# A change to a kernel

A Trainium2 kernel in Tile for eight cores. Each change is traced through the code before it is run; then its result is given, and at the end why.

## The inputs

From the reference program:

~~~python
D_MODEL = 2048
BATCH = 1
SEQ = 512
DEPTH = 1
CHUNK = 64
N_META = 16
FRONT_PAD = CHUNK - N_META
Q_BLOCK = 128
EPS = 1e-6
RET_WIDTH = D_MODEL // 2
RET_DV = 128
RET_HEADS = RET_WIDTH // RET_DV
RET_DK = 128
RET_QK = RET_HEADS * RET_DK
DIFF_WIDTH = D_MODEL // 2
DIFF_DH = 64
DIFF_DV = 2 * DIFF_DH
DIFF_HEADS = DIFF_WIDTH // DIFF_DV
DIFF_QK = DIFF_HEADS * 2 * DIFF_DH
MIX_WIDTH = RET_WIDTH + DIFF_WIDTH
IN_SIZES = [RET_QK, RET_QK, RET_WIDTH, RET_WIDTH, DIFF_QK, DIFF_QK, DIFF_WIDTH, DIFF_WIDTH]
IN_WIDTH = sum(IN_SIZES)
kernel_name = 'hymba_retention_diffattn_chunk_causal'
_drawn_inputs = setup_float32
def setup_float32(seed: int = 0) -> dict:
    key = jax.random.key(0)
    ks = jax.random.split(key, 13)
    f32 = jnp.float32
    return {
        'x': jax.random.normal(ks[0], (BATCH, SEQ, D_MODEL), f32),
        'meta_tokens': jax.random.normal(ks[1], (N_META, D_MODEL), f32),
        'norm_g': 1.0 + 0.01 * jax.random.normal(ks[2], (DEPTH, D_MODEL), f32),
        'w_in': jax.random.normal(ks[3], (DEPTH, D_MODEL, IN_WIDTH), f32) * D_MODEL ** -0.5,
        'w_out': jax.random.normal(ks[4], (DEPTH, MIX_WIDTH, D_MODEL), f32) * MIX_WIDTH ** -0.5,
        'ret_norm_g': 1.0 + 0.01 * jax.random.normal(ks[5], (DEPTH, RET_WIDTH), f32),
        'diff_norm_g': 1.0 + 0.01 * jax.random.normal(ks[6], (DEPTH, DIFF_WIDTH), f32),
        'lambda_q1': 0.1 * jax.random.normal(ks[7], (DEPTH, DIFF_DH), f32),
        'lambda_k1': 0.1 * jax.random.normal(ks[8], (DEPTH, DIFF_DH), f32),
        'lambda_q2': 0.1 * jax.random.normal(ks[9], (DEPTH, DIFF_DH), f32),
        'lambda_k2': 0.1 * jax.random.normal(ks[10], (DEPTH, DIFF_DH), f32),
        'final_norm_g': 1.0 + 0.01 * jax.random.normal(ks[11], (D_MODEL,), f32),
    }
def setup_float32(seed=0):
    import zlib
    import numpy as np
    out = dict(_drawn_inputs(seed))
    spreads = {}
    factors = {'norm_g': 5.747,
     'ret_norm_g': 55.812,
     'diff_norm_g': 64.0,
     'lambda_q1': 26.864,
     'lambda_k1': 41.952,
     'lambda_q2': 28.925,
     'lambda_k2': 43.862,
     'final_norm_g': 33.7}
    for name, (base, spread) in spreads.items():
        noise = np.random.default_rng([zlib.crc32(name.encode()), seed]).standard_normal(out[name].shape)
        drawn = base * np.exp(spread * noise) if base else spread * noise
        out[name] = __import__('jax').numpy.asarray(drawn.astype(out[name].dtype))
    for name, factor in factors.items():
        out[name] = (out[name] * factor).astype(out[name].dtype)
    return out
def setup_inputs():
    return {k: jnp.asarray(v).astype(jnp.bfloat16) for k, v in setup_float32(0).items()}
~~~

## The kernel

This version passes the check below.

~~~python
import numpy as np
import ml_dtypes
import concourse.bass as bass
from concourse import mybir
BF = mybir.dt.bfloat16
U16 = mybir.dt.uint16
F32 = mybir.dt.float32
ACT = mybir.ActivationFunctionType
ALU = mybir.AluOpType
AX = mybir.AxisListType
D = 2048
KT = 16
NM = 16
EPS = 1e-6
LAM_INIT = 0.8 - 0.6 * float(np.exp(-0.3 * 0))
NEG = -1e30
OCLIP = 2.0**66
OVER = 2.0**108
LMAX = 88.7
LAMCLIP = 2.0**115
def input_shard_spec():
    return {
        "x": (None, ("core_a", "core_b", "hbm"), None),
        "w_out": (None, None, ("core_a", "core_b", "hbm")),
        "ret_norm_g": (None, ("core_a", "core_b", "hbm")),
        "diff_norm_g": (None, ("core_a", "core_b", "hbm")),
        "final_norm_g": (("core_a", "core_b", "hbm"),),
    }
def _tables():
    bf = ml_dtypes.bfloat16
    p = np.arange(128)
    tab = np.zeros((8, 128, 1152), np.float32)
    lin = np.zeros((8, 2, 528), np.float32)
    pos = 48 + np.arange(528)
    for h in range(8):
        s8 = 2.0 ** (2 - h)
        t, s = p[:, None], p[None, :]
        c = np.where(s > t, -2.0 * s8 * (s - t), 0.0)
        c = np.where((t < 64) & (s >= 64), NEG, c)
        tab[h, :, :128] = c
        lg = np.log(np.float32(1.0 - 2.0 ** (-5.0 - h)))
        s, tt = p[:, None], np.arange(512)[None, :]
        dec = np.exp(lg * np.abs(tt - s)) * 128.0**-0.5
        dec = np.where((s >= 64) & (tt < 64), 0.0, dec)
        tab[h, :, 128:640] = dec
        tab[h, :NM, 640:] = np.exp(lg * ((64 + np.arange(512))[None, :] - (48 + np.arange(NM))[:, None])) * 128.0**-0.5
        lin[h, 0] = s8 * 64 * (pos // 64)
        lin[h, 1] = s8 * (pos % 64)
    return tab.astype(bf), lin.astype(bf)
def kernel(tc, ins, outs):
    nc = tc.nc
    out = outs[0]
    x, w_in, w_out = ins["x"], ins["w_in"], ins["w_out"]
    tab_np, lin_np = _tables()
    tab_d = nc.inline_tensor(tab_np, name="tab_const")
    lin_d = nc.inline_tensor(lin_np, name="lin_const")
    def after(inst, other, why):
        tc.add_manual_dep(inst.ins, other.ins.name, mybir.DependencyInfo(mybir.DependencyClass.Sync, mybir.DependencyReason.DATA), reason=why)
    pid = nc.sync.partition_id()
    with (
        tc.sbuf_pool(name="const", bufs=1) as cp,
        tc.sbuf_pool(name="work", bufs=3) as wk,
        tc.psum_pool(name="ptr", bufs=2) as ptr,
        tc.psum_pool(name="ppp", bufs=3) as ppp,
        tc.psum_pool(name="pat", bufs=3) as pat,
        tc.manual_schedule(),
    ):
        def psT(shape, nm):
            return ptr.tile(shape, BF, name=nm, tag="tr")
        def psP(shape, nm):
            return ppp.tile(shape, F32, name=nm, tag="pp")
        def psA(shape, nm):
            return pat.tile(shape, F32, name=nm, tag="at")
        xl = cp.tile([80, D], BF, name="xl")
        gv = cp.tile([18, 128], BF, name="gv")
        ws = {g: cp.tile([128, KT, 128], BF, name=f"w_{g}") for g in ("rq", "rk", "dq", "dk")}
        wv = cp.tile([128, KT, 256], BF, name="wv")
        wg = cp.tile([128, KT, 256], BF, name="wg")
        wo = cp.tile([128, KT, 256], BF, name="wo")
        tab = cp.tile([128, 1152], BF, name="tab")
        xs = cp.tile([64, 8, 256], BF, name="xs")
        sel1 = cp.tile([64, 128], BF, name="sel1")
        gfin = cp.tile([128, 256], BF, name="gfin")
        lqk = cp.tile([1, 4, 64], BF, name="lqk")
        qd0 = cp.tile([128, 512], BF, name="qd0")
        qd1 = cp.tile([128, 512], BF, name="qd1")
        kd0 = cp.tile([128, 528], BF, name="kd0")
        kd1 = cp.tile([128, 528], BF, name="kd1")
        xq = [cp.tile([128, 4, 528], BF, name=f"xq{q}") for q in range(4)]
        mineq = [cp.tile([128, 4, 64], BF, name=f"mineq{q}") for q in range(4)]
        rbc = cp.tile([128, 528], F32, name="rbc")
        rsend = cp.tile([128, 64], F32, name="rsend")
        ev = [cp.tile([128, 8, 2, 128], BF, name=f"ev{i}") for i in range(4)]
        mine = [cp.tile([128, 2, 128], BF, name=f"mine{i}") for i in range(4)]
        fin = [cp.tile([128, 8, 258], U16, name=f"fin{i}") for i in range(4)]
        pay = [cp.tile([128, 258], U16, name=f"pay{i}") for i in range(4)]
        def wload(dst, sec, k0=0, k1=KT):
            src = w_in[0, k0 * 128:k1 * 128, bass.ds(pid * 128 + sec * 1024, 128)].rearrange("(k p) c -> p k c", p=128)
            return nc.sync.dma_start(out=dst, in_=src)
        nc.scalar.dma_start(out=xl[0:64, 0:1024], in_=x[0, :, 0:1024])
        nc.scalar.dma_start(out=xl[64:80, :], in_=ins["meta_tokens"][:, :])
        nc.scalar.dma_start(out=gv[0:16, :], in_=ins["norm_g"][0, :].rearrange("(k p) -> k p", p=128))
        nc.scalar.dma_start(out=xl[0:64, 1024:2048], in_=x[0, :, 1024:2048])
        wload(ws["dq"][:], 4)
        wload(ws["dk"][:, 0:8, :], 5, 0, 8)
        nc.scalar.dma_start(out=gv[16:17, :], in_=ins["ret_norm_g"][:, :])
        nc.scalar.dma_start(out=gv[17:18, :], in_=ins["diff_norm_g"][:, :])
        nc.scalar.preload_act_table(ACT.Exp)
        idf = cp.tile([128, 128], F32, name="idf")
        idb = cp.tile([128, 128], BF, name="idb")
        onesf = cp.tile([128, 128], F32, name="onesf")
        avg = cp.tile([128, 1], F32, name="avg")
        mhalf = cp.tile([128, 2], F32, name="mhalf")
        vmT = cp.tile([128, 2, 128], BF, name="vmT")
        nc.gpsimd.memset(idf[:], 0.0)
        nc.gpsimd.affine_select(out=idf[:], in_=idf[:], compare_op=ALU.not_equal, fill=1.0, base=0, pattern=[[-1, 128]], channel_multiplier=1)
        nc.gpsimd.memset(vmT[:], 0.0)
        nc.vector.memset(mhalf[:], -0.5)
        nc.vector.tensor_copy(out=idb[:], in_=idf[:])
        nc.vector.memset(onesf[:], 1.0)
        nc.vector.memset(avg[:], 1.0 / 128)
        nc.vector.memset(sel1[:], 0.0)
        nc.vector.tensor_copy(out=sel1[:, 64:128], in_=idb[0:64, 0:64])
        nc.vector.memset(qd0[64:128, :], 1.0)
        nc.vector.memset(kd1[0:64, :], 0.0)
        nc.vector.memset(qd1[0:64, :], 0.0)
        nc.vector.memset(qd1[0:2, :], 1.0)
        groups = [list(range(8))]
        with tc.collective(replica_groups=groups, shared_outs=[t[:] for t in xq + ev + fin + [rbc, xs]], sems=14) as cc:
            gT = cp.tile([128, 18], F32, name="gT")
            ssq = cp.tile([80, 1], F32, name="ssq")
            rs = cp.tile([80, 1], F32, name="rs")
            junk = cp.tile([80, D], BF, name="junk")
            dgx = cp.tile([80, 80], F32, name="dgx")
            pg = psT([128, 16], "pg")
            nc.tensor.transpose(pg[:], gv[0:16, :], idb[0:16, 0:16])
            nc.vector.tensor_copy(out=gT[:, 0:16], in_=pg[:])
            nc.scalar.activation(out=junk[:], in_=xl[:], func=ACT.Square, accum_out=ssq[:])
            evq = []
            pts = []
            for q in range(4):
                if q % 2 == 0:
                    pt = psT([128, 8, 80], "pt")
                    pts.append(pt)
                o = 4 * (q % 2)
                for kk in range(4):
                    k = 4 * q + kk
                    nc.tensor.transpose(pt[:, o + kk, :], xl[:, k * 128:(k + 1) * 128], idb[0:80, 0:80])
                gb = gT[:, 4 * q:4 * q + 4].unsqueeze(2).to_broadcast([128, 4, 64])
                evq.append(nc.vector.tensor_tensor(out=mineq[q][:], in0=pt[:, o:o + 4, 0:64], in1=gb, op=ALU.mult))
                inc = cc.remote_dma_broadcast_einops(xq[q][:, :, 16:528], mineq[q][:], remote_sem=cc.sems[q], repeat="R p k t -> S p k (R t)")
                cc.wait_inc(cc.sems[q], inc, acquire=[xq[q][:, :, 16:528]])
            nc.gpsimd.tensor_scalar(out=rs[:], in0=ssq[:], scalar1=1.0 / D, scalar2=EPS, op0=ALU.mult, op1=ALU.add)
            nc.gpsimd.tensor_tensor(out=rs[:], in0=rs[:], in1=mhalf[0:80, 0:1], op=ALU.pow)
            for q in range(4):
                gm = gT[:, 4 * q:4 * q + 4].unsqueeze(2).to_broadcast([128, 4, 16])
                nc.vector.tensor_tensor(out=xq[q][:, :, 0:16], in0=pts[q // 2][:, 4 * (q % 2):4 * (q % 2) + 4, 64:80], in1=gm, op=ALU.mult)
            nc.vector.tensor_scalar(out=dgx[:], in0=idf[0:80, 0:80], scalar1=rs[:], scalar2=None, op0=ALU.mult)
            pr = psA([128, 80], "pr")
            nc.tensor.matmul(pr[:], lhsT=onesf[0:80, :], rhs=dgx[:], start=True, stop=True)
            nc.vector.tensor_copy(out=rsend[:], in_=pr[:, 0:64])
            nc.vector.tensor_copy(out=rbc[:, 0:16], in_=pr[:, 64:80])
            inc = cc.remote_dma_broadcast_einops(rbc[:, 16:528], rsend[:], remote_sem=cc.sems[4], repeat="R p t -> S p (R t)")
            cc.wait_inc(cc.sems[4], inc, acquire=[rbc[:, 16:528]])
            pg2 = psT([128, 18], "pg2")
            nc.tensor.transpose(pg2[:], gv[0:18, :], idb[0:18, 0:18])
            nc.vector.tensor_scalar(out=gT[:, 16:17], in0=pg2[:, 16:17], scalar1=0.5, scalar2=None, op0=ALU.mult)
            nc.vector.tensor_scalar(out=gT[:, 17:18], in0=pg2[:, 17:18], scalar1=0.5 * (1.0 - LAM_INIT), scalar2=None, op0=ALU.mult)
            after(wload(ws["dk"][:, 8:16, :], 5, 8, 16), evq[0], "between the x quarters")
            for j, nm in enumerate(("lambda_q1", "lambda_k1", "lambda_q2", "lambda_k2")):
                nc.sync.dma_start(out=lqk[:, j, :], in_=ins[nm][:, :])
            nc.sync.dma_start(out=kd0[64:66, :], in_=lin_d[bass.ds(pid, 1), :, :].rearrange("o p f -> (o p) f"))
            nc.sync.dma_start(out=kd1[0:2, :], in_=lin_d[bass.ds(pid, 1), :, :].rearrange("o p f -> (o p) f"))
            after(wload(ws["rk"][:, 0:8, :], 1, 0, 8), evq[3], "behind the x exchange")
            wload(ws["rk"][:, 8:16, :], 1, 8, 16)
            nc.sync.dma_start(out=tab[:], in_=tab_d[bass.ds(pid, 1), :, :].rearrange("o p f -> (o p) f"))
            wload(ws["rq"][:], 0)
            wload(wv[:, :, 0:128], 2)
            wload(wv[:, :, 128:256], 6)
            wload(wg[:, :, 0:128], 3)
            wload(wg[:, :, 128:256], 7)
            nc.sync.dma_start(out=wo[:], in_=w_out[0].rearrange("(k p) c -> p k c", p=128))
            nc.sync.dma_start(out=gfin[:], in_=ins["final_norm_g"].rearrange("(o c) -> o c", o=1).to_broadcast([128, 256]))
            rqT = cp.tile([128, 512], BF, name="rqT")
            rkT = cp.tile([128, 528], BF, name="rkT")
            def xcol(k, a, n):
                return xq[k // 4][:, k % 4, a:a + n]
            QSPAN = ((16, 256), (272, 256))
            KSPAN = ((0, 272), (272, 256))
            def proj_T(ps, w, span, k0, k1):
                a, n = span
                for k in range(k0, k1):
                    nc.tensor.matmul(ps[:, 0:n], lhsT=w[:, k, :], rhs=xcol(k, a, n), start=k == 0, stop=k == KT - 1)
            def evac(dst, ps, p0, p1, span, c0):
                a, n = span
                nc.vector.tensor_tensor(out=dst[p0:p1, c0:c0 + n], in0=ps[p0:p1, 0:n], in1=rbc[p0:p1, a:a + n], op=ALU.mult)
            acc = [psP([128, 512], "pj") for _ in range(3)] + [psA([128, 512], "pj")]
            plan = [("dq", QSPAN[0]), ("dk", KSPAN[0]), ("dk", KSPAN[1]), ("dq", QSPAN[1])]
            order = {0: (0, 3, 1, 2), 1: (0, 3, 1, 2), 2: (0, 3, 1, 2), 3: (0, 1, 2, 3)}
            for q in range(4):
                for m in order[q]:
                    proj_T(acc[m], ws[plan[m][0]], plan[m][1], 4 * q, 4 * q + 4)
            AT = {}
            ST = {}
            nlam = cp.tile([128, 1], F32, name="nlam")
            def scores(i, c):
                nk = 16 + 128 * (i + 1)
                pieces = [(0, nk)] if nk <= 512 else [(0, 272), (272, nk)]
                npc = len(pieces)
                if c == 0:
                    l = wk.tile([128, 2, 2], F32, name="l", tag="l", bufs=4)
                    ST[i] = (l, [], npc)
                l, P, _ = ST[i]
                q, k, kp = (qd0, kd0, 66) if c == 0 else (qd1, kd1, 128)
                mx = wk.tile([128, 2], F32, name="mx", tag="mx", bufs=4)
                bias = wk.tile([128, 1], F32, name="bias", tag="bias", bufs=4)
                Pt = wk.tile([128, 528], BF, name=f"P{c}", tag=f"P{c}", bufs=3)
                pss = []
                for j, (a, b) in enumerate(pieces):
                    ps = psA([128, 512], "sc")
                    last = b == nk
                    nc.tensor.matmul(ps[:, 0:b - a], lhsT=q[0:kp, 128 * i:128 * i + 128], rhs=k[0:kp, a:b], start=True, stop=not last)
                    if last:
                        nc.tensor.matmul(ps[:, b - a - 128:b - a], lhsT=idb[:], rhs=tab[:, 0:128], start=False, stop=True)
                    nc.vector.tensor_reduce(out=mx[:, j:j + 1], in_=ps[:, 0:b - a], axis=AX.X, op=ALU.max)
                    pss.append(ps)
                if npc == 2:
                    nc.vector.tensor_scalar(out=bias[:], in0=mx[:, 0:1], scalar1=mx[:, 1:2], scalar2=-0.125, op0=ALU.max, op1=ALU.mult)
                else:
                    nc.vector.tensor_scalar(out=bias[:], in0=mx[:, 0:1], scalar1=-0.125, scalar2=None, op0=ALU.mult)
                for j, (a, b) in enumerate(pieces):
                    nc.scalar.activation(out=Pt[:, a:b], in_=pss[j][:, 0:b - a], func=ACT.Exp, scale=0.125, bias=bias[:], accum_out=l[:, c, j:j + 1])
                P.append(Pt)
            def combine(i):
                l, P, npc = ST[i]
                r = wk.tile([128, 2], F32, name="r", tag="r", bufs=4)
                if npc == 2:
                    nc.vector.tensor_tensor(out=r[:], in0=l[:, :, 0], in1=l[:, :, 1], op=ALU.add)
                    nc.vector.reciprocal(out=r[:], in_=r[:])
                else:
                    nc.vector.reciprocal(out=r[:], in_=l[:, :, 0])
                dg0 = wk.tile([128, 128], BF, name="dg0", tag="dg0", bufs=2)
                dg1 = wk.tile([128, 128], BF, name="dg1", tag="dg1", bufs=2)
                nc.vector.tensor_scalar(out=dg0[:], in0=idb[:], scalar1=r[:, 0:1], scalar2=None, op0=ALU.mult)
                nc.vector.tensor_scalar(out=dg1[:], in0=idb[:], scalar1=r[:, 1:2], scalar2=nlam[:], op0=ALU.mult, op1=ALU.mult)
                at = cp.tile([128, 128 * (i + 2)], BF, name=f"at{i}")
                blocks = [0] + [16 + 128 * j for j in range(i + 1)]
                for g0 in range(0, len(blocks), 4):
                    grp = blocks[g0:g0 + 4]
                    pt = psA([128, 512], "pat")
                    for m, a in enumerate(grp):
                        nc.tensor.matmul(pt[:, 128 * m:128 * m + 128], lhsT=P[0][:, a:a + 128], rhs=dg0[:], start=True, stop=False)
                        nc.tensor.matmul(pt[:, 128 * m:128 * m + 128], lhsT=P[1][:, a:a + 128], rhs=dg1[:], start=False, stop=True)
                    n = 128 * len(grp)
                    nc.scalar.copy(out=at[:, 128 * g0:128 * g0 + n], in_=pt[:, 0:n])
                AT[i] = at
            rcol = cp.tile([128, 4], F32, name="rcol")
            def lam_and_cols():
                ljunk = cp.tile([1, 64], F32, name="ljunk")
                lsum = cp.tile([1, 2], F32, name="lsum")
                lexp = cp.tile([1, 2], F32, name="lexp")
                lneg = cp.tile([1, 1], F32, name="lneg")
                for j in range(2):
                    nc.vector.scalar_tensor_tensor(out=ljunk[:], in0=lqk[:, 2 * j, :], scalar=1.0, in1=lqk[:, 2 * j + 1, :], op0=ALU.mult, op1=ALU.mult, accum_out=lsum[:, j:j + 1])
                nc.vector.tensor_scalar_min(out=lsum[:], in0=lsum[:], scalar1=LMAX)
                nc.scalar.activation(out=lexp[:], in_=lsum[:], func=ACT.Exp)
                nc.vector.scalar_tensor_tensor(out=lneg[:], in0=lexp[:, 1:2], scalar=-LAM_INIT, in1=lexp[:, 0:1], op0=ALU.add, op1=ALU.subtract)
                nc.vector.tensor_scalar(out=lneg[:], in0=lneg[:], scalar1=LAMCLIP, scalar2=-LAMCLIP, op0=ALU.min, op1=ALU.max)
                pc = psA([128, 5], "pc")
                nc.tensor.matmul(pc[:, 0:1], lhsT=onesf[0:1, :], rhs=lneg[:], start=True, stop=True)
                for i in range(4):
                    nc.tensor.matmul(pc[:, 1 + i:2 + i], lhsT=rbc[:, 16 + 128 * i:144 + 128 * i], rhs=avg[:], start=True, stop=True)
                nc.vector.tensor_copy(out=nlam[:], in_=pc[:, 0:1])
                nc.vector.tensor_copy(out=rcol[:], in_=pc[:, 1:5])
            evac(qd0, acc[0], 0, 64, QSPAN[0], 0)
            evac(kd0, acc[1], 0, 64, KSPAN[0], 0)
            evac(qd1, acc[0], 64, 128, QSPAN[0], 0)
            evac(kd1, acc[1], 64, 128, KSPAN[0], 0)
            pk = [psP([128, 512], "pk") for _ in range(2)]
            scores(0, 0)
            scores(0, 1)
            for h in range(2):
                proj_T(pk[h], ws["rk"], KSPAN[h], 0, 8)
            inc = cc.remote_dma_broadcast_einops(xs[:], xl[0:64, :].rearrange("p (s f) -> p s f", s=8), remote_sem=cc.sems[13], rearrange="R p S f -> S p R f")
            cc.wait_inc(cc.sems[13], inc, acquire=[xs[:]])
            evac(qd0, acc[3], 0, 64, QSPAN[1], 256)
            evac(qd1, acc[3], 64, 128, QSPAN[1], 256)
            lam_and_cols()
            evac(kd0, acc[2], 0, 64, KSPAN[1], 272)
            evac(kd1, acc[2], 64, 128, KSPAN[1], 272)
            scores(1, 0)
            scores(1, 1)
            for h in range(2):
                proj_T(pk[h], ws["rk"], KSPAN[h], 8, 16)
                evac(rkT, pk[h], 0, 128, KSPAN[h], KSPAN[h][0])
            combine(0)
            scores(2, 0)
            scores(2, 1)
            pq = psP([128, 512], "pq")
            proj_T(pq, ws["rq"], QSPAN[0], 0, 16)
            evac(rqT, pq, 0, 128, QSPAN[0], 0)
            combine(1)
            scores(3, 0)
            pq = psP([128, 512], "pq")
            proj_T(pq, ws["rq"], QSPAN[1], 0, 16)
            evac(rqT, pq, 0, 128, QSPAN[1], 256)
            combine(2)
            scores(3, 1)
            V = {}
            vm = cp.tile([128, 256], BF, name="vm")
            def values(i):
                ps = psP([128, 512], "pv")
                for k in range(KT):
                    nc.tensor.matmul(ps[:, 0:256], lhsT=xcol(k, 16 + 128 * i, 128), rhs=wv[:, k, :], start=k == 0, stop=k == KT - 1)
                v = cp.tile([128, 256], BF, name=f"v{i}")
                nc.scalar.activation(out=v[:], in_=ps[:, 0:256], func=ACT.Copy, scale=rcol[:, i:i + 1])
                V[i] = v
            values(0)
            psm = psP([128, 2, 16], "pvm")
            for h in range(2):
                for k in range(KT):
                    nc.tensor.matmul(psm[:, h, :], lhsT=wv[:, k, 128 * h:128 * h + 128], rhs=xcol(k, 0, 16), start=k == 0, stop=k == KT - 1)
            nc.vector.tensor_tensor(out=vmT[:, :, 0:16], in0=psm[:], in1=rbc[:, 0:16].unsqueeze(1).to_broadcast([128, 2, 16]), op=ALU.mult)
            combine(3)
            AR = {}
            for j in range(4):
                n = 512 - 128 * j
                ps = psA([128, 512], "rsc")
                nc.tensor.matmul(ps[:, 0:n], lhsT=rkT[:, 16 + 128 * j:144 + 128 * j], rhs=rqT[:, 128 * j:512], start=True, stop=True)
                ar = cp.tile([128, n], BF, name=f"ar{j}")
                nc.vector.tensor_tensor(out=ar[:], in0=ps[:, 0:n], in1=tab[:, 128:128 + n], op=ALU.mult)
                AR[j] = ar
            ps = psA([128, 512], "rscm")
            nc.tensor.matmul(ps[:], lhsT=rkT[:, 0:128], rhs=rqT[:], start=True, stop=True)
            arm = cp.tile([128, 512], BF, name="arm")
            nc.vector.tensor_tensor(out=arm[:], in0=ps[:], in1=tab[:, 640:1152], op=ALU.mult)
            pt = psT([128, 2, 128], "pvt")
            for h in range(2):
                nc.tensor.transpose(pt[:, h, :], vmT[:, h, :], idb[:])
            nc.scalar.copy(out=vm[:], in_=pt[:].rearrange("p h e -> p (h e)"))
            onT = [cp.tile([128, 2, 128], BF, name=f"onT{i}") for i in range(4)]
            ON = {}
            def attend(i):
                at = AT[i]
                po = psA([128, 256], "po")
                nc.tensor.matmul(po[:, 128:256], lhsT=at[:, 0:128], rhs=vm[:, 128:256], start=True, stop=False)
                for j in range(i + 1):
                    nc.tensor.matmul(po[:, 128:256], lhsT=at[:, 128 * (j + 1):128 * (j + 2)], rhs=V[j][:, 128:256], start=False, stop=j == i)
                nc.tensor.matmul(po[:, 0:128], lhsT=arm[:, 128 * i:128 * i + 128], rhs=vm[:, 0:128], start=True, stop=False)
                for j in range(i + 1):
                    nc.tensor.matmul(po[:, 0:128], lhsT=AR[j][:, 128 * (i - j):128 * (i - j) + 128], rhs=V[j][:, 0:128], start=False, stop=j == i)
                st = wk.tile([128, 6], F32, name="st", tag="st", bufs=4)
                mv = wk.tile([128, 3], F32, name="mv", tag="mv", bufs=4)
                sc = wk.tile([128, 2], F32, name="sc2", tag="sc2", bufs=4)
                jk = wk.tile([128, 128], F32, name="jk", tag="jk", bufs=2)
                dss = wk.tile([128, 1], F32, name="dss", tag="dss", bufs=4)
                od = wk.tile([128, 128], F32, name="od", tag="od", bufs=2)
                on = wk.tile([128, 256], BF, name="on", tag="on", bufs=2)
                nc.vector.tensor_scalar(out=od[:], in0=po[:, 128:256], scalar1=OCLIP, scalar2=-OCLIP, op0=ALU.min, op1=ALU.max)
                nc.scalar.activation(out=jk[:], in_=od[:], func=ACT.Square, scale=2.0**-10, accum_out=dss[:])
                nc.vector.bn_stats(out=st[:], in_=po[:, 0:128])
                nc.vector.bn_aggr(out=mv[:, 0:2], in_=st[:])
                nc.vector.tensor_scalar(out=mv[:, 2:3], in0=dss[:], scalar1=OVER, scalar2=2.0**13, op0=ALU.min, op1=ALU.mult)
                nc.gpsimd.tensor_scalar(out=sc[:], in0=mv[:, 1:3], scalar1=EPS, scalar2=None, op0=ALU.add)
                nc.gpsimd.tensor_tensor(out=sc[:], in0=sc[:], in1=mhalf[:], op=ALU.pow)
                nc.vector.scalar_tensor_tensor(out=sc[:, 1:2], in0=dss[:], scalar=OVER, in1=sc[:, 1:2], op0=ALU.is_lt, op1=ALU.mult)
                nc.vector.tensor_scalar(out=on[:, 128:256], in0=od[:], scalar1=sc[:, 1:2], scalar2=None, op0=ALU.mult)
                nc.vector.tensor_scalar(out=on[:, 0:128], in0=po[:, 0:128], scalar1=mv[:, 0:1], scalar2=sc[:, 0:1], op0=ALU.subtract, op1=ALU.mult)
                ON[i] = on
            def turn(i):
                pt = psT([128, 2, 128], "pon")
                for h in range(2):
                    nc.tensor.transpose(pt[:, h, :], ON[i][:, 128 * h:128 * h + 128], idb[:])
                for h in range(2):
                    nc.scalar.activation(out=onT[i][:, h, :], in_=pt[:, h, :], func=ACT.Copy, scale=gT[:, 16 + h:17 + h])
            PG = {}
            def gate_mm(i, h):
                if h == 0:
                    PG[i] = psP([128, 2, 128], "pgate")
                for k in range(KT):
                    nc.tensor.matmul(PG[i][:, h, :], lhsT=wg[:, k, 128 * h:128 * h + 128], rhs=xcol(k, 16 + 128 * i, 128), start=k == 0, stop=k == KT - 1)
            def gate_mix(i):
                a = 16 + 128 * i
                z = wk.tile([128, 2, 128], BF, name="z", tag="z", bufs=2)
                th = wk.tile([128, 2, 128], BF, name="th", tag="th", bufs=2)
                zo = wk.tile([128, 2, 128], BF, name="zo", tag="zo", bufs=2)
                nc.vector.tensor_tensor(out=z[:], in0=PG[i][:], in1=rbc[:, a:a + 128].unsqueeze(1).to_broadcast([128, 2, 128]), op=ALU.mult)
                nc.scalar.activation(out=th[:], in_=z[:], func=ACT.Tanh, scale=0.5)
                nc.vector.tensor_tensor(out=zo[:], in0=z[:], in1=onT[i][:], op=ALU.mult)
                nc.vector.scalar_tensor_tensor(out=mine[i][:], in0=th[:], scalar=1.0, in1=zo[:], op0=ALU.add, op1=ALU.mult)
                inc = cc.remote_dma_broadcast_einops(ev[i][:].rearrange("p r h t -> p r (h t)"), mine[i][:].rearrange("p h t -> p (h t)"), remote_sem=cc.sems[5 + i], repeat="R p f -> S p R f")
                cc.wait_inc(cc.sems[5 + i], inc, acquire=[ev[i][:]])
            def outproj(i):
                py = psP([128, 256], "py")
                nc.tensor.matmul(py[:], lhsT=idb[0:64, :], rhs=xs[:, 2 * i, :], start=True, stop=False)
                nc.tensor.matmul(py[:], lhsT=sel1[:], rhs=xs[:, 2 * i + 1, :], start=False, stop=False)
                for k in range(KT):
                    nc.tensor.matmul(py[:], lhsT=ev[i][:, k % 8, k // 8, :], rhs=wo[:, k, :], start=False, stop=k == KT - 1)
                hj = wk.tile([128, 256], BF, name="hj", tag="hj", bufs=2)
                nc.scalar.activation(out=hj[:], in_=py[:], func=ACT.Square, accum_out=pay[i][:, 256:258].bitcast(F32))
                nc.vector.tensor_tensor(out=pay[i][:, 0:256].bitcast(BF), in0=py[:], in1=gfin[:], op=ALU.mult)
                inc = cc.remote_dma_broadcast_einops(fin[i][:], pay[i][:], remote_sem=cc.sems[9 + i], repeat="R p f -> S p R f")
                cc.wait_inc(cc.sems[9 + i], inc, acquire=[fin[i][:]])
            def finish(i):
                fs = wk.tile([128, 1], F32, name="fs", tag="fs", bufs=4)
                nc.vector.tensor_reduce(out=fs[:], in_=fin[i][:, :, 256:258].bitcast(F32), axis=AX.XY, op=ALU.add)
                nc.gpsimd.tensor_scalar(out=fs[:], in0=fs[:], scalar1=1.0 / D, scalar2=EPS, op0=ALU.mult, op1=ALU.add)
                nc.gpsimd.tensor_tensor(out=fs[:], in0=fs[:], in1=mhalf[:, 0:1], op=ALU.pow)
                ot = wk.tile([128, 8, 256], BF, name="ot", tag="ot", bufs=4)
                rows = out[0, 128 * i:128 * i + 128, :].rearrange("p (r f) -> p r f", r=8)
                if i < 3:
                    nc.vector.tensor_scalar(out=ot[:], in0=fin[i][:, :, 0:256].bitcast(BF), scalar1=fs[:], scalar2=None, op0=ALU.mult)
                    nc.sync.dma_start(out=rows, in_=ot[:])
                else:
                    for a, b in ((0, 4), (4, 8)):
                        nc.vector.tensor_scalar(out=ot[:, a:b, :], in0=fin[i][:, a:b, 0:256].bitcast(BF), scalar1=fs[:], scalar2=None, op0=ALU.mult)
                        nc.sync.dma_start(out=rows[:, a:b, :], in_=ot[:, a:b, :])
            values(1)
            attend(0)
            values(2)
            attend(1)
            turn(0)
            values(3)
            attend(2)
            turn(1)
            gate_mm(0, 0)
            attend(3)
            turn(2)
            gate_mm(0, 1)
            gate_mix(0)
            gate_mm(1, 0)
            turn(3)
            gate_mm(1, 1)
            gate_mix(1)
            for i in (2, 3):
                gate_mm(i, 0)
                gate_mm(i, 1)
                gate_mix(i)
            outproj(0)
            outproj(1)
            finish(0)
            outproj(2)
            finish(1)
            outproj(3)
            finish(2)
            finish(3)
~~~

## The check

Each version is built for the chip and then run in the instruction-level simulator with its race detector on. The run must end, and the outputs must be finite and agree with the reference within bounds. A version can fail by a data race, a semaphore race, a deadlock, NaN or inf, wrong values, a read of memory that it has not written, or a refusal by the build. The simulator fills memory that was never written with NaN and refuses most reads of bytes that still belong to an earlier tile. Tile gives a tile its slot at its first write; tiles of one tag take their slots in the order in which the code first writes them, while other ready work may be reordered; a deadlock over slots is found when the kernel is built. The race detector takes semaphore waits and drains, with what follows from them, as order. Queue order serves between TensorE's matmuls and transposes, except in the row-tile case below; on another engine it does not order a compute instruction's write after an earlier compute instruction's read, whatever the distance. It also counts as data races, when nothing orders them, two engines on one PSUM bank and 32-partition quadrant, reads included; two matmuls from different row tiles of one tiling mode into one bank and quadrant; and two Pool instructions in which different Q7 cores both read or both write the same 16 partitions, the cores being counted from each operand's start partition. A wait on an engine's compute instruction covers its earlier compute instructions. Most reads of SBUF or PSUM bytes last written under another tensor's name are refused, padding included.

## Change 1, to the kernel above

~~~diff
--- before.py
+++ after.py
@@ -56,7 +56,6 @@
     lin_d = nc.inline_tensor(lin_np, name="lin_const")
     def after(inst, other, why):
         tc.add_manual_dep(inst.ins, other.ins.name, mybir.DependencyInfo(mybir.DependencyClass.Sync, mybir.DependencyReason.DATA), reason=why)
-    pid = nc.sync.partition_id()
     with (
         tc.sbuf_pool(name="const", bufs=1) as cp,
         tc.sbuf_pool(name="work", bufs=3) as wk,
@@ -77,9 +76,10 @@
         wv = cp.tile([128, KT, 256], BF, name="wv")
         wg = cp.tile([128, KT, 256], BF, name="wg")
         wo = cp.tile([128, KT, 256], BF, name="wo")
-        tab = cp.tile([128, 1152], BF, name="tab")
-        xs = cp.tile([64, 8, 256], BF, name="xs")
-        sel1 = cp.tile([64, 128], BF, name="sel1")
+        tab = cp.tile([128, 1024], BF, name="tab")
+        tabc = cp.tile([128, 128], BF, name="tabc")
+        xa = cp.tile([64, 8, 256], BF, name="xa")
+        xs = cp.tile([128, 4, 256], BF, name="xs")
         gfin = cp.tile([128, 256], BF, name="gfin")
         lqk = cp.tile([1, 4, 64], BF, name="lqk")
         qd0 = cp.tile([128, 512], BF, name="qd0")
@@ -97,10 +97,11 @@
         def wload(dst, sec, k0=0, k1=KT):
             src = w_in[0, k0 * 128:k1 * 128, bass.ds(pid * 128 + sec * 1024, 128)].rearrange("(k p) c -> p k c", p=128)
             return nc.sync.dma_start(out=dst, in_=src)
-        nc.scalar.dma_start(out=xl[0:64, 0:1024], in_=x[0, :, 0:1024])
+        nc.sync.dma_start(out=xl[0:64, 0:1024], in_=x[0, :, 0:1024])
+        pid = nc.sync.partition_id()
+        nc.scalar.dma_start(out=xl[0:64, 1024:2048], in_=x[0, :, 1024:2048])
         nc.scalar.dma_start(out=xl[64:80, :], in_=ins["meta_tokens"][:, :])
         nc.scalar.dma_start(out=gv[0:16, :], in_=ins["norm_g"][0, :].rearrange("(k p) -> k p", p=128))
-        nc.scalar.dma_start(out=xl[0:64, 1024:2048], in_=x[0, :, 1024:2048])
         wload(ws["dq"][:], 4)
         wload(ws["dk"][:, 0:8, :], 5, 0, 8)
         nc.scalar.dma_start(out=gv[16:17, :], in_=ins["ret_norm_g"][:, :])
@@ -119,14 +120,12 @@
         nc.vector.tensor_copy(out=idb[:], in_=idf[:])
         nc.vector.memset(onesf[:], 1.0)
         nc.vector.memset(avg[:], 1.0 / 128)
-        nc.vector.memset(sel1[:], 0.0)
-        nc.vector.tensor_copy(out=sel1[:, 64:128], in_=idb[0:64, 0:64])
         nc.vector.memset(qd0[64:128, :], 1.0)
         nc.vector.memset(kd1[0:64, :], 0.0)
         nc.vector.memset(qd1[0:64, :], 0.0)
         nc.vector.memset(qd1[0:2, :], 1.0)
         groups = [list(range(8))]
-        with tc.collective(replica_groups=groups, shared_outs=[t[:] for t in xq + ev + fin + [rbc, xs]], sems=14) as cc:
+        with tc.collective(replica_groups=groups, shared_outs=[t[:] for t in xq + ev + fin + [rbc, xa]], sems=14) as cc:
             gT = cp.tile([128, 18], F32, name="gT")
             ssq = cp.tile([80, 1], F32, name="ssq")
             rs = cp.tile([80, 1], F32, name="rs")
@@ -171,10 +170,11 @@
                 nc.sync.dma_start(out=lqk[:, j, :], in_=ins[nm][:, :])
             nc.sync.dma_start(out=kd0[64:66, :], in_=lin_d[bass.ds(pid, 1), :, :].rearrange("o p f -> (o p) f"))
             nc.sync.dma_start(out=kd1[0:2, :], in_=lin_d[bass.ds(pid, 1), :, :].rearrange("o p f -> (o p) f"))
+            nc.sync.dma_start(out=tabc[:], in_=tab_d[bass.ds(pid, 1), :, 0:128].rearrange("o p f -> (o p) f"))
             after(wload(ws["rk"][:, 0:8, :], 1, 0, 8), evq[3], "behind the x exchange")
             wload(ws["rk"][:, 8:16, :], 1, 8, 16)
-            nc.sync.dma_start(out=tab[:], in_=tab_d[bass.ds(pid, 1), :, :].rearrange("o p f -> (o p) f"))
             wload(ws["rq"][:], 0)
+            nc.sync.dma_start(out=tab[:], in_=tab_d[bass.ds(pid, 1), :, 128:1152].rearrange("o p f -> (o p) f"))
             wload(wv[:, :, 0:128], 2)
             wload(wv[:, :, 128:256], 6)
             wload(wg[:, :, 0:128], 3)
@@ -221,7 +221,7 @@
                     last = b == nk
                     nc.tensor.matmul(ps[:, 0:b - a], lhsT=q[0:kp, 128 * i:128 * i + 128], rhs=k[0:kp, a:b], start=True, stop=not last)
                     if last:
-                        nc.tensor.matmul(ps[:, b - a - 128:b - a], lhsT=idb[:], rhs=tab[:, 0:128], start=False, stop=True)
+                        nc.tensor.matmul(ps[:, b - a - 128:b - a], lhsT=idb[:], rhs=tabc[:], start=False, stop=True)
                     nc.vector.tensor_reduce(out=mx[:, j:j + 1], in_=ps[:, 0:b - a], axis=AX.X, op=ALU.max)
                     pss.append(ps)
                 if npc == 2:
@@ -231,7 +231,8 @@
                 for j, (a, b) in enumerate(pieces):
                     nc.scalar.activation(out=Pt[:, a:b], in_=pss[j][:, 0:b - a], func=ACT.Exp, scale=0.125, bias=bias[:], accum_out=l[:, c, j:j + 1])
                 P.append(Pt)
-            def combine(i):
+            DG = {}
+            def weights(i):
                 l, P, npc = ST[i]
                 r = wk.tile([128, 2], F32, name="r", tag="r", bufs=4)
                 if npc == 2:
@@ -243,6 +244,10 @@
                 dg1 = wk.tile([128, 128], BF, name="dg1", tag="dg1", bufs=2)
                 nc.vector.tensor_scalar(out=dg0[:], in0=idb[:], scalar1=r[:, 0:1], scalar2=None, op0=ALU.mult)
                 nc.vector.tensor_scalar(out=dg1[:], in0=idb[:], scalar1=r[:, 1:2], scalar2=nlam[:], op0=ALU.mult, op1=ALU.mult)
+                DG[i] = (dg0, dg1)
+            def combine(i):
+                P = ST[i][1]
+                dg0, dg1 = DG[i]
                 at = cp.tile([128, 128 * (i + 2)], BF, name=f"at{i}")
                 blocks = [0] + [16 + 128 * j for j in range(i + 1)]
                 for g0 in range(0, len(blocks), 4):
@@ -255,89 +260,101 @@
                     nc.scalar.copy(out=at[:, 128 * g0:128 * g0 + n], in_=pt[:, 0:n])
                 AT[i] = at
             rcol = cp.tile([128, 4], F32, name="rcol")
-            def lam_and_cols():
-                ljunk = cp.tile([1, 64], F32, name="ljunk")
-                lsum = cp.tile([1, 2], F32, name="lsum")
-                lexp = cp.tile([1, 2], F32, name="lexp")
-                lneg = cp.tile([1, 1], F32, name="lneg")
-                for j in range(2):
-                    nc.vector.scalar_tensor_tensor(out=ljunk[:], in0=lqk[:, 2 * j, :], scalar=1.0, in1=lqk[:, 2 * j + 1, :], op0=ALU.mult, op1=ALU.mult, accum_out=lsum[:, j:j + 1])
-                nc.vector.tensor_scalar_min(out=lsum[:], in0=lsum[:], scalar1=LMAX)
-                nc.scalar.activation(out=lexp[:], in_=lsum[:], func=ACT.Exp)
-                nc.vector.scalar_tensor_tensor(out=lneg[:], in0=lexp[:, 1:2], scalar=-LAM_INIT, in1=lexp[:, 0:1], op0=ALU.add, op1=ALU.subtract)
-                nc.vector.tensor_scalar(out=lneg[:], in0=lneg[:], scalar1=LAMCLIP, scalar2=-LAMCLIP, op0=ALU.min, op1=ALU.max)
-                pc = psA([128, 5], "pc")
-                nc.tensor.matmul(pc[:, 0:1], lhsT=onesf[0:1, :], rhs=lneg[:], start=True, stop=True)
-                for i in range(4):
-                    nc.tensor.matmul(pc[:, 1 + i:2 + i], lhsT=rbc[:, 16 + 128 * i:144 + 128 * i], rhs=avg[:], start=True, stop=True)
-                nc.vector.tensor_copy(out=nlam[:], in_=pc[:, 0:1])
-                nc.vector.tensor_copy(out=rcol[:], in_=pc[:, 1:5])
+            ljunk = cp.tile([1, 64], F32, name="ljunk")
+            lsum = cp.tile([1, 2], F32, name="lsum")
+            lexp = cp.tile([1, 2], F32, name="lexp")
+            lneg = cp.tile([1, 1], F32, name="lneg")
+            for j in range(2):
+                nc.vector.scalar_tensor_tensor(out=ljunk[:], in0=lqk[:, 2 * j, :], scalar=1.0, in1=lqk[:, 2 * j + 1, :], op0=ALU.mult, op1=ALU.mult, accum_out=lsum[:, j:j + 1])
+            nc.vector.tensor_scalar_min(out=lsum[:], in0=lsum[:], scalar1=LMAX)
+            nc.scalar.activation(out=lexp[:], in_=lsum[:], func=ACT.Exp)
+            nc.vector.scalar_tensor_tensor(out=lneg[:], in0=lexp[:, 1:2], scalar=-LAM_INIT, in1=lexp[:, 0:1], op0=ALU.add, op1=ALU.subtract)
+            nc.vector.tensor_scalar(out=lneg[:], in0=lneg[:], scalar1=LAMCLIP, scalar2=-LAMCLIP, op0=ALU.min, op1=ALU.max)
             evac(qd0, acc[0], 0, 64, QSPAN[0], 0)
             evac(kd0, acc[1], 0, 64, KSPAN[0], 0)
             evac(qd1, acc[0], 64, 128, QSPAN[0], 0)
             evac(kd1, acc[1], 64, 128, KSPAN[0], 0)
             pk = [psP([128, 512], "pk") for _ in range(2)]
+            proj_T(pk[0], ws["rk"], KSPAN[0], 0, 8)
             scores(0, 0)
             scores(0, 1)
-            for h in range(2):
-                proj_T(pk[h], ws["rk"], KSPAN[h], 0, 8)
-            inc = cc.remote_dma_broadcast_einops(xs[:], xl[0:64, :].rearrange("p (s f) -> p s f", s=8), remote_sem=cc.sems[13], rearrange="R p S f -> S p R f")
-            cc.wait_inc(cc.sems[13], inc, acquire=[xs[:]])
             evac(qd0, acc[3], 0, 64, QSPAN[1], 256)
             evac(qd1, acc[3], 64, 128, QSPAN[1], 256)
-            lam_and_cols()
+            proj_T(pk[1], ws["rk"], KSPAN[1], 0, 8)
+            pc = psA([128, 5], "pc")
+            nc.tensor.matmul(pc[:, 0:1], lhsT=onesf[0:1, :], rhs=lneg[:], start=True, stop=True)
+            for i in range(4):
+                nc.tensor.matmul(pc[:, 1 + i:2 + i], lhsT=rbc[:, 16 + 128 * i:144 + 128 * i], rhs=avg[:], start=True, stop=True)
+            nc.vector.tensor_copy(out=nlam[:], in_=pc[:, 0:1])
+            nc.vector.tensor_copy(out=rcol[:], in_=pc[:, 1:5])
+            scores(1, 0)
+            scores(1, 1)
             evac(kd0, acc[2], 0, 64, KSPAN[1], 272)
             evac(kd1, acc[2], 64, 128, KSPAN[1], 272)
-            scores(1, 0)
-            scores(1, 1)
-            for h in range(2):
-                proj_T(pk[h], ws["rk"], KSPAN[h], 8, 16)
-                evac(rkT, pk[h], 0, 128, KSPAN[h], KSPAN[h][0])
+            weights(0)
+            proj_T(pk[0], ws["rk"], KSPAN[0], 8, 16)
             combine(0)
             scores(2, 0)
             scores(2, 1)
-            pq = psP([128, 512], "pq")
-            proj_T(pq, ws["rq"], QSPAN[0], 0, 16)
-            evac(rqT, pq, 0, 128, QSPAN[0], 0)
+            weights(1)
+            proj_T(pk[1], ws["rk"], KSPAN[1], 8, 16)
+            evac(rkT, pk[0], 0, 128, KSPAN[0], 0)
             combine(1)
+            evac(rkT, pk[1], 0, 128, KSPAN[1], 272)
+            pq = [psP([128, 512], "pq") for _ in range(2)]
+            proj_T(pq[0], ws["rq"], QSPAN[0], 0, 8)
             scores(3, 0)
-            pq = psP([128, 512], "pq")
-            proj_T(pq, ws["rq"], QSPAN[1], 0, 16)
-            evac(rqT, pq, 0, 128, QSPAN[1], 256)
+            weights(2)
+            proj_T(pq[0], ws["rq"], QSPAN[0], 8, 16)
             combine(2)
+            proj_T(pq[1], ws["rq"], QSPAN[1], 0, 8)
             scores(3, 1)
+            weights(3)
+            evac(rqT, pq[0], 0, 128, QSPAN[0], 0)
+            proj_T(pq[1], ws["rq"], QSPAN[1], 8, 16)
+            evac(rqT, pq[1], 0, 128, QSPAN[1], 256)
             V = {}
             vm = cp.tile([128, 256], BF, name="vm")
-            def values(i):
-                ps = psP([128, 512], "pv")
-                for k in range(KT):
-                    nc.tensor.matmul(ps[:, 0:256], lhsT=xcol(k, 16 + 128 * i, 128), rhs=wv[:, k, :], start=k == 0, stop=k == KT - 1)
-                v = cp.tile([128, 256], BF, name=f"v{i}")
-                nc.scalar.activation(out=v[:], in_=ps[:, 0:256], func=ACT.Copy, scale=rcol[:, i:i + 1])
-                V[i] = v
-            values(0)
+            AR = {}
+            PV = {}
+            arm = cp.tile([128, 512], BF, name="arm")
+            def values(i, k0=0, k1=KT):
+                if k0 == 0:
+                    PV[i] = psP([128, 512], "pv")
+                for k in range(k0, k1):
+                    nc.tensor.matmul(PV[i][:, 0:256], lhsT=xcol(k, 16 + 128 * i, 128), rhs=wv[:, k, :], start=k == 0, stop=k == KT - 1)
+                if k1 == KT:
+                    v = cp.tile([128, 256], BF, name=f"v{i}")
+                    nc.scalar.activation(out=v[:], in_=PV[i][:, 0:256], func=ACT.Copy, scale=rcol[:, i:i + 1])
+                    V[i] = v
+            def ret_scores(j):
+                n = 512 - 128 * j
+                ps = psA([128, 512], "rsc")
+                nc.tensor.matmul(ps[:, 0:n], lhsT=rkT[:, 16 + 128 * j:144 + 128 * j], rhs=rqT[:, 128 * j:512], start=True, stop=True)
+                ar = cp.tile([128, n], BF, name=f"ar{j}")
+                nc.vector.tensor_tensor(out=ar[:], in0=ps[:, 0:n], in1=tab[:, 0:n], op=ALU.mult)
+                AR[j] = ar
+            values(0, 0, 8)
+            combine(3)
+            ret_scores(0)
+            values(0, 8, 16)
+            ret_scores(1)
             psm = psP([128, 2, 16], "pvm")
             for h in range(2):
                 for k in range(KT):
                     nc.tensor.matmul(psm[:, h, :], lhsT=wv[:, k, 128 * h:128 * h + 128], rhs=xcol(k, 0, 16), start=k == 0, stop=k == KT - 1)
             nc.vector.tensor_tensor(out=vmT[:, :, 0:16], in0=psm[:], in1=rbc[:, 0:16].unsqueeze(1).to_broadcast([128, 2, 16]), op=ALU.mult)
-            combine(3)
-            AR = {}
-            for j in range(4):
-                n = 512 - 128 * j
-                ps = psA([128, 512], "rsc")
-                nc.tensor.matmul(ps[:, 0:n], lhsT=rkT[:, 16 + 128 * j:144 + 128 * j], rhs=rqT[:, 128 * j:512], start=True, stop=True)
-                ar = cp.tile([128, n], BF, name=f"ar{j}")
-                nc.vector.tensor_tensor(out=ar[:], in0=ps[:, 0:n], in1=tab[:, 128:128 + n], op=ALU.mult)
-                AR[j] = ar
             ps = psA([128, 512], "rscm")
             nc.tensor.matmul(ps[:], lhsT=rkT[:, 0:128], rhs=rqT[:], start=True, stop=True)
-            arm = cp.tile([128, 512], BF, name="arm")
-            nc.vector.tensor_tensor(out=arm[:], in0=ps[:], in1=tab[:, 640:1152], op=ALU.mult)
+            nc.vector.tensor_tensor(out=arm[:], in0=ps[:], in1=tab[:, 512:1024], op=ALU.mult)
+            values(1, 0, 8)
             pt = psT([128, 2, 128], "pvt")
             for h in range(2):
                 nc.tensor.transpose(pt[:, h, :], vmT[:, h, :], idb[:])
             nc.scalar.copy(out=vm[:], in_=pt[:].rearrange("p h e -> p (h e)"))
+            ret_scores(2)
+            ret_scores(3)
+            values(1, 8, 16)
             onT = [cp.tile([128, 2, 128], BF, name=f"onT{i}") for i in range(4)]
             ON = {}
             def attend(i):
@@ -392,45 +409,50 @@
                 cc.wait_inc(cc.sems[5 + i], inc, acquire=[ev[i][:]])
             def outproj(i):
                 py = psP([128, 256], "py")
-                nc.tensor.matmul(py[:], lhsT=idb[0:64, :], rhs=xs[:, 2 * i, :], start=True, stop=False)
-                nc.tensor.matmul(py[:], lhsT=sel1[:], rhs=xs[:, 2 * i + 1, :], start=False, stop=False)
+                nc.tensor.matmul(py[:], lhsT=idb[:], rhs=xs[:, i, :], start=True, stop=False)
                 for k in range(KT):
-                    nc.tensor.matmul(py[:], lhsT=ev[i][:, k % 8, k // 8, :], rhs=wo[:, k, :], start=False, stop=k == KT - 1)
+                    mm = nc.tensor.matmul(py[:], lhsT=ev[i][:, k % 8, k // 8, :], rhs=wo[:, k, :], start=False, stop=k == KT - 1)
                 hj = wk.tile([128, 256], BF, name="hj", tag="hj", bufs=2)
-                nc.scalar.activation(out=hj[:], in_=py[:], func=ACT.Square, accum_out=pay[i][:, 256:258].bitcast(F32))
-                nc.vector.tensor_tensor(out=pay[i][:, 0:256].bitcast(BF), in0=py[:], in1=gfin[:], op=ALU.mult)
+                sq = nc.scalar.activation(out=hj[:], in_=py[:], func=ACT.Square, accum_out=pay[i][:, 256:258].bitcast(F32))
+                hg = nc.vector.tensor_tensor(out=pay[i][:, 0:256].bitcast(BF), in0=py[:], in1=gfin[:], op=ALU.mult)
+                after(hg, mm, "reads the finished accumulator")
+                tc.declare_no_dep(hg.ins, sq.ins, reason="disjoint columns of the payload")
                 inc = cc.remote_dma_broadcast_einops(fin[i][:], pay[i][:], remote_sem=cc.sems[9 + i], repeat="R p f -> S p R f")
                 cc.wait_inc(cc.sems[9 + i], inc, acquire=[fin[i][:]])
-            def finish(i):
+                return hg
+            FS = {}
+            def factor(i):
                 fs = wk.tile([128, 1], F32, name="fs", tag="fs", bufs=4)
                 nc.vector.tensor_reduce(out=fs[:], in_=fin[i][:, :, 256:258].bitcast(F32), axis=AX.XY, op=ALU.add)
                 nc.gpsimd.tensor_scalar(out=fs[:], in0=fs[:], scalar1=1.0 / D, scalar2=EPS, op0=ALU.mult, op1=ALU.add)
                 nc.gpsimd.tensor_tensor(out=fs[:], in0=fs[:], in1=mhalf[:, 0:1], op=ALU.pow)
-                ot = wk.tile([128, 8, 256], BF, name="ot", tag="ot", bufs=4)
+                FS[i] = fs
+            def store(i, a=0, b=8):
+                if a == 0:
+                    OT[i] = wk.tile([128, 8, 256], BF, name="ot", tag="ot", bufs=4)
+                nc.vector.tensor_scalar(out=OT[i][:, a:b, :], in0=fin[i][:, a:b, 0:256].bitcast(BF), scalar1=FS[i][:], scalar2=None, op0=ALU.mult)
                 rows = out[0, 128 * i:128 * i + 128, :].rearrange("p (r f) -> p r f", r=8)
-                if i < 3:
-                    nc.vector.tensor_scalar(out=ot[:], in0=fin[i][:, :, 0:256].bitcast(BF), scalar1=fs[:], scalar2=None, op0=ALU.mult)
-                    nc.sync.dma_start(out=rows, in_=ot[:])
-                else:
-                    for a, b in ((0, 4), (4, 8)):
-                        nc.vector.tensor_scalar(out=ot[:, a:b, :], in0=fin[i][:, a:b, 0:256].bitcast(BF), scalar1=fs[:], scalar2=None, op0=ALU.mult)
-                        nc.sync.dma_start(out=rows[:, a:b, :], in_=ot[:, a:b, :])
-            values(1)
+                return nc.sync.dma_start(out=rows[:, a:b, :], in_=OT[i][:, a:b, :])
+            OT = {}
             attend(0)
+            inc = cc.remote_dma_broadcast_einops(xa[:], xl[0:64, :].rearrange("p (s f) -> p s f", s=8), remote_sem=cc.sems[13], rearrange="R p S f -> S p R f")
+            cc.wait_inc(cc.sems[13], inc, acquire=[xa[:]])
+            for h in range(2):
+                nc.sync.dma_start(out=xs[64 * h:64 * h + 64, :, :], in_=xa[:, h::2, :])
             values(2)
             attend(1)
+            values(3)
             turn(0)
-            values(3)
             attend(2)
+            gate_mm(0, 0)
             turn(1)
-            gate_mm(0, 0)
             attend(3)
-            turn(2)
             gate_mm(0, 1)
             gate_mix(0)
+            turn(2)
             gate_mm(1, 0)
+            gate_mm(1, 1)
             turn(3)
-            gate_mm(1, 1)
             gate_mix(1)
             for i in (2, 3):
                 gate_mm(i, 0)
@@ -438,9 +460,14 @@
                 gate_mix(i)
             outproj(0)
             outproj(1)
-            finish(0)
+            factor(0)
+            store(0)
             outproj(2)
-            finish(1)
-            outproj(3)
-            finish(2)
-            finish(3)
+            factor(1)
+            hg3 = outproj(3)
+            after(store(1), hg3, "behind the last exchange")
+            factor(2)
+            store(2)
+            factor(3)
+            store(3, 0, 4)
+            store(3, 4, 8)
~~~

### Trace

1. The hunks, in the diff's order.
   - `pid` is read after a first sync DMA. The x halves go to sync and scalar.
   - `tab` shrinks to [128,1024], and `tabc` [128,128] takes the causal columns.
   - `xs` becomes [128,4,256], local. `xa` [64,8,256] becomes the shared target on `sems[13]`. `sel1` goes.
   - `combine` splits into `weights` (tags r, dg0, dg1) and `combine` (tag at).
   - The lambda code moves out of its function. Projections, `scores`, `values` and `ret_scores` are re-interleaved (tags pp, at).
   - `outproj` uses one x matmul, and gains `after(hg, mm, ...)` and `declare_no_dep(hg.ins, sq.ins, ...)`.
   - `finish` splits into `factor` and `store`. One store waits for `hg3`.

2. `pid`: is it bound before use? `wload` is a closure, and its first call, `wload(ws["dq"][:], 4)`, follows `pid = nc.sync.partition_id()`. The later `bass.ds(pid, 1)` uses follow too. The xl pieces cover rows 0-63 columns 0:1024 and 1024:2048, and rows 64-79 in full, so all 80 rows that `Square` and the transposes read are written.

3. Table split: do the columns agree? `tabc` gets 0:128 and `tab` gets 128:1152.
   - Old 128:640 is now 0:512, read as `tab[:, 0:n]` with n = 512, 384, 256, 128.
   - Old 640:1152 is now 512:1024, read by `arm`.
   - `scores` reads `tabc[:]` with `idb[:]`, 128 by 128, into the last 128 columns.

   All values match.

4. x gather: `xa[:, R, :]` holds the 64 rows of rank R. For h=0, `xa[:, 0::2, :]` is ranks 0, 2, 4, 6 to partitions 0-63. For h=1, ranks 1, 3, 5, 7 go to partitions 64-127. So `xs[:, i, :]` holds tokens 128i to 128i+127, and `idb[:]` against it gives the same residual as the old pair with `sel1`. Both sides are [64,4,256] with partitions in dim 0. The read of `xa` follows `cc.wait_inc(cc.sems[13], inc, acquire=[xa[:]])`, and all 128 partitions of `xs` are written before `outproj(0)`.

5. SBUF growth: `xs` 2,048 B new, `sel1` 256 B gone, table unchanged, `xa` as the old `xs`: 1,792 B per partition. The large tiles sum to far below the roughly 208 KiB usable.

6. Early scores: does `scores(1, c)` read kd columns not yet written, now that the `acc[2]` evacuation comes later? At i=1, nk = 16+256 = 272, exactly `KSPAN[0]`, columns 0-271. Its q columns 128-255 lie in `QSPAN[0]`. `scores(2, c)` needs nk=400 and q 256-383, and both evacuations precede it. At i=3, nk=528 gives pieces 0:272 and 272:528, two at-slots of three.

7. Tag pp, three slots: acc0, acc1, acc2; then pk0 after acc0's two evacuations, pk1 after acc1's, pq0 after acc2's, pq1 after `evac(rkT, pk[0], ...)`, PV0 after pk1's. psm takes pq0's slot and PV1 takes pq1's, both evacuated earlier in the code. Then PV2, PV3, PG0 and so on, each behind evacuated tiles. Tag at: pr, acc3, two score tiles, pc. s01 takes pr's slot, and pc needs acc3 or s00, both read out above it. No cycle.

8. Tags in `wk`. dg0 and dg1 have two slots: weights 0, combine 0, weights 1, combine 1, weights 2; the third reuses what `combine(0)` released. P0 has three: `scores(3, 0)` follows `combine(0)`. `on` has two: on2, in `attend(2)`, needs `turn(0)`, and on3 needs `turn(1)`. Each comes before it in the code.

9. First reads. `nlam` and `rcol` are copied from `pc` before `weights(0)` and the value activations. `lneg` is computed before the `pc` matmul. `vm` is copied before `attend(0)`. V[1] is done by `values(1, 8, 16)`; V[2] and V[3] precede attends 2 and 3. `PV[i]` accumulates k 0-7, then 8-15, with start only at k=0, and each is in its own bank.

10. `outproj`. `py` [128,256] F32 is 1,024 B, one bank, all four quadrants. The readers are:
    - `sq = nc.scalar.activation(out=hj[:], in_=py[:], func=ACT.Square, ...)` on ScalarE;
    - `hg = nc.vector.tensor_tensor(..., in0=py[:], in1=gfin[:], ...)` on VectorE.

    Question: is the declared independence true? The payload argument holds: `sq` writes U16 columns 256:258, bytes 512-515, and `hg` writes columns 0:256, bytes 0-511. The reason given covers only that.

11. The two also share `py`. On its PSUM page the Trainium skill says that any two different engines on one bank and quadrant at once collide, ScalarE read with VectorE read included. Tile normally closes this by serializing same-bank pairs. That edge runs between exactly `hg` and `sq`, the pair named in `tc.declare_no_dep(hg.ins, sq.ins, ...)`. The line `after(hg, mm, "reads the finished accumulator")` restores the order behind the last matmul, which `hg` would otherwise have had through `sq`; this fits the reading that the edge to `sq` goes entirely.

12. Does anything else order them? At i=0, `sq` waits on the k=15 matmul, and so does `hg`; both become ready at the same semaphore. `hg` reads only `py` and `gfin`, and `sq` produces `hj` and the accumulator, which `hg` does not read. The queues of ScalarE and VectorE are independent. A join comes only later, as at the broadcast of `pay[0]`. At i=1, 2 and 3 the pair repeats. So two engines read one bank in all four quadrants with no wait between them in either direction. The code of `declare_no_dep` is not printed; whether it spares the bank edge cannot be seen.

13. The tail. `store(1)` runs after `outproj(3)`, and its DMA waits for `hg3`, which comes earlier in the code and depends on nothing of the store: no cycle. `FS[1]` comes from `factor(1)` and is one of four slots. `OT = {}` is bound before the first `store`. `store(3, 0, 4)` allocates, and the second half writes 4:8 of the same tile.

14. Weighing. Slots, gathers, table columns and stores hold. The fault to expect is the unordered pair of PSUM reads of `py`, first met in `outproj(0)` and present on every schedule, since no wait separates them. The values would likely agree in a simulator, so the race detector should be what reports it, as a bank conflict. The remaining doubt is whether the declaration removes the bank edge.

Verdict before the run: it fails with a data race (chance of passing: 17 in 100).

### Result

The version failed with a data race.

~~~text
concourse.bass_interp.WorkerRaceCondition: Worker process crashed during simulation: 1 (exit code 1), 2 (exit code 1), 3 (exit code 1), 5 (exit code 1), 6 (exit code 1), 7 (exit code 1)
Worker 1 raised bass_rust.PsumBankConflict: PSUM bank conflict (core 0): DVE READ(py_1015) and the earlier Activation READ(py_1015) both use PSUM bank 4, partitions 0-31, and nothing orders them: the earlier instruction is Activation instruction #44 and engine DVE is only synchronized with Activation instructions through #43. Two engines may not access one 2048-byte PSUM bank within the same 32-partition quadrant at the same time, reads included and whether or not their bytes overlap (here partitions 0-127 on Activation and 0-127 on DVE): the bank is one single-ported RAM per partition and the [cut]
Prior Instruction I-1034 : ACT Activation wait:S[PE_88]>=482 out=[dt.bfloat16@hj_1033_set:[[256, 128], [1, 256]], dt.float32@pay0_152_set+128:[[129, 128], [1, 1]]] in=[dt.float32@py_1015_set:[[256, 128], [1, 256]], 0, 1, 0] func=ActivationFunctionType.Square  update:S[Activation_88]++1 layer=timed_kernel
Current Instruction I-1035 : DVE TensorTensor wait:S[PE_88]>=482 out=[dt.bfloat16@pay0_152_set:[[258, 128], [1, 256]]] in=[dt.float32@py_1015_set:[[256, 128], [1, 256]], dt.bfloat16@gfin_124_set:[[256, 128], [1, 256]]] op=AluOpType.mult  update:S[DVE_88]++1 layer=timed_kernel
Prior Instruction Traceback:
File "kernel.py", line 461, in kernel
outproj(0)
File "kernel.py", line 416, in outproj
sq = nc.scalar.activation(out=hj[:], in_=py[:], func=ACT.Square, accum_out=pay[i][:, 2
~~~

## Trying a fix

Steps 11 and 12 found this. `sq` is I-1034 on Activation (#44), `hg` is I-1035 on DVE, synchronized only through #43; both wait for `PE_88` >= 482 and read `py`, bank 4. `tc.declare_no_dep(hg.ins, sq.ins, ...)` must go, so that Tile orders the two bank reads again.

~~~diff
--- before.py
+++ after.py
@@ -417,5 +417,4 @@
                 hg = nc.vector.tensor_tensor(out=pay[i][:, 0:256].bitcast(BF), in0=py[:], in1=gfin[:], op=ALU.mult)
                 after(hg, mm, "reads the finished accumulator")
-                tc.declare_no_dep(hg.ins, sq.ins, reason="disjoint columns of the payload")
                 inc = cc.remote_dma_broadcast_einops(fin[i][:], pay[i][:], remote_sem=cc.sems[9 + i], repeat="R p f -> S p R f")
                 cc.wait_inc(cc.sems[9 + i], inc, acquire=[fin[i][:]])
~~~

Without the declaration, Tile makes `hg` wait for `sq` at all four calls of `outproj`. `sq` depends on nothing that `hg` produces, so no cycle arises, and no tile or byte is added. The kept `after(hg, mm, ...)` is redundant but true. The remaining risk is a fault behind the first one, in the later collectives, `factor`, or the `store(1)` that waits for `hg3`; the traced order there holds. Chance of passing: 90 in 100.

The patched version passed the check.

The run confirms that the failing version lacked only the order between `sq` and `hg`; the patched version was not run on a chip. The patch cures the fault and gives up the overlap of the Square with the `gfin` product in each `outproj`. The reordered stores, the split table and the new x gather stay. `after(hg, mm, ...)` stays too, and is redundant. No other printed line declares such an independence.

## Why change 1 failed

The deciding rule, that two engines may not use one PSUM bank and quadrant at once, reads included, stands in the message and in the Trainium skill's PSUM page. In the first kernel the same two reads carried no declaration, so Tile's own edge between instructions on one bank ordered them.

The fault could show on a chip too: for streams of accesses that overlap, the skill reports ScalarE-read with VectorE-read on one bank and quadrant raising the collision error on 20 of 20 executes, mostly with wrong data. This kernel on a chip: not run.

The trace in hindsight. The forecast of a data race was right. Steps 10 to 12 decided it and hold: step 10 saw that the stated reason "covers only that", the payload; step 11 tied the dropped edge to the shared input; step 12 found no other order.

Steps 11 and 12 rested on a reading of `declare_no_dep`, whose code is not printed, and step 14 left that doubt open. The failing run settles it: the bank edge went. The message shows only the pair of `outproj(0)`; the repeats at i=1, 2 and 3 do not appear in it, but the same line served all four calls. The patched version passed, so no second fault in the check's reach was hidden behind the first.

To carry over. When a change declares two instructions independent because their outputs are disjoint, check everything else that both touch, inputs included: two engines on one PSUM bank and quadrant still need an order, reads included and whether or not their bytes overlap.
